# A change to a kernel

A Trainium2 kernel in raw Bass. Each change is traced through the code before it is run; then its result is given, and at the end why.

## The inputs

From the reference program:

~~~python
D_MODEL = 1024
BATCH = 1
SEQ = 256
DEPTH = 2
DEC_BATCH = 8
DEC_SEQ = 4
PAST_LEN = 2048
PAGE_SIZE = 128
N_MIXERS = 2
N_CONV_LAYERS = (DEPTH + N_MIXERS - 1) // N_MIXERS
N_RET_LAYERS = DEPTH // N_MIXERS
CONV_DIM = D_MODEL
CONV_WIDTH = 3
RET_HEADS = 4
RET_DK = D_MODEL // RET_HEADS
RET_DV = 2 * RET_DK
RET_CHUNK = 128
ROPE_BASE = 10000.0
N_MEM = 256
XA_HEADS = 4
XA_DIM = D_MODEL // XA_HEADS
XA_WIDTH = XA_HEADS * XA_DIM
N_GROUPS = 4
EXPERTS_PER_GROUP = 8
N_EXPERTS = N_GROUPS * EXPERTS_PER_GROUP
TOP_K_IN_GROUP = 2
EXPERT_FF = 256
EPS = 1e-6
CONV_MIX_W = 3 * CONV_DIM
CONV_IN = CONV_MIX_W + XA_WIDTH
CONV_OUT_IN = CONV_DIM + XA_WIDTH
RET_MIX_W = 2 * RET_HEADS * RET_DK + 2 * RET_HEADS * RET_DV
RET_IN = RET_MIX_W + XA_WIDTH
RET_OUT_IN = RET_HEADS * RET_DV + XA_WIDTH
kernel_name = 'hybrid_conv_retention_hmoe_step'
_drawn_inputs = setup_inputs
def setup_inputs(seed: int = 0) -> dict:
    key = jax.random.key(seed)
    ks = jax.random.split(key, 24)
    f32 = jnp.float32
    def nrm(k, shape, scale):
        return jax.random.normal(k, shape, f32) * scale
    return {
        'x_prompt': nrm(ks[0], (BATCH, SEQ, D_MODEL), 1.0),
        'x_sample': nrm(ks[1], (DEC_BATCH, DEC_SEQ, D_MODEL), 1.0),
        'state_conv': nrm(ks[2], (N_CONV_LAYERS, DEC_BATCH, CONV_WIDTH - 1, CONV_DIM), 1.0),
        'state_ret': nrm(ks[3], (N_RET_LAYERS, DEC_BATCH, RET_HEADS, RET_DK, RET_DV), 0.25),
        'cache_mem_k': nrm(ks[4], (DEPTH, DEC_BATCH, N_MEM, XA_HEADS, XA_DIM), 1.0),
        'cache_mem_v': nrm(ks[5], (DEPTH, DEC_BATCH, N_MEM, XA_HEADS, XA_DIM), 1.0),
        'mem_prompt': nrm(ks[6], (BATCH, N_MEM, D_MODEL), 1.0),
        'norm_mix': 1.0 + nrm(ks[7], (DEPTH, D_MODEL), 0.02),
        'norm_ffn': 1.0 + nrm(ks[8], (DEPTH, D_MODEL), 0.02),
        'mem_norm': 1.0 + nrm(ks[9], (DEPTH, D_MODEL), 0.02),
        'w_mem_kv': nrm(ks[10], (DEPTH, D_MODEL, 2 * XA_WIDTH), D_MODEL ** -0.5),
        'conv_w_in': nrm(ks[11], (N_CONV_LAYERS, D_MODEL, CONV_IN), D_MODEL ** -0.5),
        'conv_w': nrm(ks[12], (N_CONV_LAYERS, CONV_WIDTH, CONV_DIM), CONV_WIDTH ** -0.5),
        'conv_w_out': nrm(ks[13], (N_CONV_LAYERS, CONV_OUT_IN, D_MODEL), CONV_OUT_IN ** -0.5),
        'ret_w_in': nrm(ks[14], (N_RET_LAYERS, D_MODEL, RET_IN), D_MODEL ** -0.5),
        'ret_gn': 1.0 + nrm(ks[15], (N_RET_LAYERS, RET_HEADS * RET_DV), 0.02),
        'ret_w_out': nrm(ks[16], (N_RET_LAYERS, RET_OUT_IN, D_MODEL), RET_OUT_IN ** -0.5),
        'moe_w_group': nrm(ks[17], (DEPTH, D_MODEL, N_GROUPS), D_MODEL ** -0.5),
        'moe_w_router': nrm(ks[18], (DEPTH, D_MODEL, N_EXPERTS), D_MODEL ** -0.5),
        'moe_w_gate_up': nrm(ks[19], (DEPTH, N_EXPERTS, D_MODEL, 2 * EXPERT_FF), D_MODEL ** -0.5),
        'moe_w_down': nrm(ks[20], (DEPTH, N_EXPERTS, EXPERT_FF, D_MODEL), EXPERT_FF ** -0.5),
        'final_norm': 1.0 + nrm(ks[21], (D_MODEL,), 0.02),
    }
def setup_inputs(seed=0):
    import zlib
    import numpy as np
    out = dict(_drawn_inputs(seed))
    spreads = {}
    factors = {'mem_norm': 2.768, 'ret_gn': 3.099, 'final_norm': 2.752}
    for name, (base, spread) in spreads.items():
        noise = np.random.default_rng([zlib.crc32(name.encode()), seed]).standard_normal(out[name].shape)
        drawn = base * np.exp(spread * noise) if base else spread * noise
        out[name] = __import__('jax').numpy.asarray(drawn.astype(out[name].dtype))
    for name, factor in factors.items():
        out[name] = (out[name] * factor).astype(out[name].dtype)
    return out
~~~

## The kernel

This version passes the check below. Parts that the changes do not touch are left out, as marked.

~~~python
from contextlib import ExitStack
import numpy as np
import concourse.bass as bass
from concourse import mybir
F32 = mybir.dt.float32
I32 = mybir.dt.int32
U32 = mybir.dt.uint32
ALU = mybir.AluOpType
ACT = mybir.ActivationFunctionType
AX = mybir.AxisListType
P = 128
D = 1024
# ... lines 13 to 15 left out
T = TP + TD
# ... lines 17 to 20 left out
FF = 256
NE, NG = 32, 4
EPG = NE // NG
EPS = 1e-6
SLOT = 4096
R = 7
SPILL = 6
FILL = 1
CAP = 32
PASSES = -(-T // CAP)
PK = 4
PACKS = NE // PK
SPILL_PE = {"picked": 1, "turned": 2, "gate_up": 3, "gates_turned": 4, "act_turned": 5, "rows": 6}
SPILL_DVE = {"began": 1, "selected": 2, "gated": 3, "x_out": 7, "xt_out": 9, "gates_out": 10, "silu": 11, "act": 12,
             "actT_out": 13, "rows_out": 15, "added": 23}
STEP_PE, STEP_DVE = 14, 22
FIRST = ((0, 2), (2, 4), (4, 8))
PIECE = (0, 0, 1, 1, 2, 2, 2, 2)
BIG = 3.0e38
BLK = [(0, 128), (128, 128), (256, 32)]
# ... lines 41 to 47 stand in the diff
        out += [("gu", (l, i, c)) for c in range(4)]
        if l == 0 and i in MEMORY_IN:
            out.append(("kv1", MEMORY_IN[i]))
        out += [("dn", (l, i, n)) for n in range(2)]
    return out
HOLD = 3
RIN_BLOCKS = (2, 3, 5, 6, 8, 9, 11, 12)
SEQ_B = ([("rin", 0)]
         + [x for h in range(H) for x in [("rin", 3 * h + c) for c in (1, 2, 3)] + [("st", 2 * h + f) for f in range(2)]]
         + [("rin", 13)]
         + [("kc1", c) for c in range(4)] + [("vc1", c) for c in range(4)] + [("rout", c) for c in range(6)])
SEQ = SEQ_A + pack_sequence(0) + SEQ_B + pack_sequence(1)
EXTRA = {("gu", (0, 1, 1)): 0, ("gu", (0, 1, 2)): 4, ("gu", (1, 1, 1)): 1, ("gu", (1, 1, 2)): 2, ("gu", (1, 1, 3)): 3,
         ("gu", (0, 0, 3)): 5, ("gu", (1, 0, 3)): 6,
         ("dn", (1, 2, 1)): 8, ("gu", (1, 3, 0)): 9, ("dn", (0, 2, 1)): 10,
         ("dn", (0, 2, 0)): 11}
# ... lines 64 to 70 stand in the diff
                                      (("gu", (1, 1, 3)), 0), (("gu", (1, 1, 3)), 1)),
                  ("dn", (1, 1, 0)): ((("gu", (1, 1, 2)), 0), (("gu", (1, 0, 3)), 1)),
                  ("dn", (1, 1, 1)): ((("gu", (1, 0, 3)), 2), (("gu", (1, 0, 3)), 3), (("gu", (1, 0, 3)), 4)),
                  ("gu", (1, 3, 1)): ((("dn", (1, 2, 1)), 0), (("gu", (1, 3, 0)), 0))}
BY_HALVES = {("gu", (0, 1, 3)): 0, ("dn", (1, 1, 0)): 1}
HELD_BEFORE = {("dn", (1, 2, 1)): ("gu", (1, 1, 1)), ("gu", (1, 3, 0)): ("gu", (1, 1, 2)),
               ("dn", (0, 2, 1)): ("gu", (0, 1, 1)), ("dn", (0, 2, 0)): ("gu", (0, 1, 2))}
SPLIT = ("gu", (1, 2, 0))
RING = [name for name in SEQ if name not in EXTRA]
for held in range(HOLD + 1):
    RING.insert(RING.index(("rin", 0)) + 1 + R * held, ("held", held))
AT = {name: n for n, name in enumerate(RING)}
LOADS = {name: sum(1 for m in range(n % R, n + 1, R) if RING[m][0] != "held") for n, name in enumerate(RING)}
SPILL_AT = {("dn", (l, PACKS - 1, 1)): l for l in range(2)}
def constant_columns():
    cols = [("ident", P), ("ones", P), ("tri", P), ("cos", T), ("sin", T),
            ("decay", H * 2 * P), ("dmask", TD), ("inner", H * NS), ("tail", 2 * H), ("kvm", 2 * H), ("fold", P),
            ("neghalf", 3), ("thr", PASSES - 1), ("slots", CAP)]
    at, out = 0, {}
    for n, w in cols:
# ... lines 91 to 103 left out
def build(nc, a):
    with ExitStack() as ctx:
# ... lines 106 to 108 left out
        def S(name):
            if name not in sems:
                sems[name] = ctx.enter_context(nc.semaphore(name))
            return sems[name]
# ... lines 113 to 115 left out
        xT_ = sb("xT", KD * T)
# ... lines 117 to 119 left out
        bank = [ctx.enter_context(nc.psum_tensor(f"bank{i}", [P, 512], F32)) for i in range(8)]
        def C(name, rows=P):
            o, w = CC[name]
            return cst[0:rows, o:o + w]
# ... lines 124 to 126 left out
        def ar(off, n):
            return arena[:, off:off + n]
        def v3(ap, k):
            return ap.rearrange("p (k t) -> p k t", k=k)
        def v4(ap, o, k):
            return ap.rearrange("p (o k n) -> p o k n", o=o, k=k)
        HM1, KTO, VO, SQO, CATO, PHO, QMO = 0, 2048, 4096, 6144, 8448, 15360, 18688
        xT, hT = v3(xT_[:, :], KD), v3(hT_[:, :], KD)
# ... lines 135 to 142 left out
        qx = v3(ar(PHO, 8 * T), 8)
# ... lines 144 to 151 left out
        kept = v3(ar(PHO + 2752, T), 2)
        u_sb = v3(ar(PHO + 2752 + T, T), 2)
# ... lines 154 to 157 left out
        zr = v3(ar(PHO, 4 * T), 4)
        kept_r, u_r, rot2 = v3(ar(PHO + 4 * T, T), 2), v3(ar(PHO + 5 * T, T), 2), ar(PHO + 6 * T, T)
        full = [ar(SQO + 576 + 306 * i, 306) for i in range(2)]
        yc = [ar(SQO + 1188 + 288 * i, T) for i in range(2)]
        stc = v3(ar(PHO + 2304, 128), 8)
        cvp = v3(ar(PHO + 2432, 16), 8)
        cvs = v3(ar(PHO + 2448, 128), 8)
# ... lines 165 to 168 left out
        qTh, kTh = v3(ar(PHO, 576), 2), v3(ar(PHO + 576, 576), 2)
        vtok = v3(ar(PHO + 2304, 1024), 2)
        s1, on = v3(ar(HM1, 1024), 2), v3(ar(HM1 + 1024, 1024), 2)
        ktail, ST = v3(ar(SQO, 512), 2), ar(SQO + 512, 384)
        rot = ar(SQO + 896, 288)
        dec = CATO + 16 * T
        early = v3(ar(CATO + 2048, KD * T), KD)
        cosr, sinr = ar(SQO + 1184, T), ar(SQO + 1472, T)
        vdec, odec, ocr = ar(dec, 512), ar(dec + 512, 512), ar(dec + 1024, 512)
        kvar = [ar(dec + 1536 + 256 * i, 256) for i in range(2)]
        STd = ar(dec + 2048, TD)
        th = [ar(SQO + 1184 + 288 * i, T) for i in range(2)]
        bn6, mv, gv = small[:, 36:48], small[:, 48:52], small[:, 52:56]
        idle = small[0:1, 62:63]
        nrm = ar(PHO + 2752, 576)
        ms, rstd = nrm[:, 0:288], nrm[:, 288:576]
        ro = [PHO]
        def rt(n, dt=F32):
            x = ar(ro[0], n)
            ro[0] += n
# ... lines 189 to 202 stand in the diff
        cmx, cgt, npf = rt(1), rt(PASSES - 1), rt(1)
        rk = v3(rt(3 * NE), 3)
        router = rt(576)
        wr_sb, lpart = router[:, 0:288], router[:, 288:576]
        ms3, rstd3 = rt(3), rt(3)
        npass = small[:, 60:62].bitcast(I32)
        ROUTE = 1728
        assert ro[0] <= PHO + ROUTE and PHO + ROUTE + 3072 <= 20992
        XGO = CATO + 2048 + SLOT
        htok_ = v3(ar(PHO + ROUTE, 2048), 2)
        htok = [htok_[:, b, :] for b in range(2)]
        htok3 = ar(PHO + ROUTE + 2048, 256)
        yo_, xg_ = [ar(CATO + o, 1024) for o in (2048, 4096)], [ar(CATO + o, 1024) for o in (3072, 5120)]
        onehot = ar(SQO, 3 * P).rearrange("p (b c s) -> p b c s", b=3, c=PK)
        gated = ar(SQO + 384, 3 * P).rearrange("p (b c s) -> p b c s", b=3, c=PK)
        onehot_m, gated_m = v3(ar(SQO, 3 * P), 3), v3(ar(SQO + 384, 3 * P), 3)
        act_, tg = ar(SQO + 768, FF), ar(SQO + 1024, FF)
        actT = v3(ar(SQO + 1280, FF), 2)
        GT = ar(SQO + (KD - 1) * T, T)
# ... lines 222 to 229 left out
        def beside(name):
            half, waves = SLOT // 2, CC["cos"][0]
            return {0: (ar(CATO, half), ar(CATO + 4608, 1536), ar(CATO + 4096, 512)),
# ... lines 233 to 236 left out
                    5: (ar(PHO + ROUTE + 2304, 1536), ar(KTO + 1024, 1024), ar(SQO + 768, 1536)),
# ... lines 238 to 243 left out
        def first_half():
            waves = CC["cos"][0]
            return ar(PHO + ROUTE + 2304, 1536), cst[:, waves + 1088:waves + 1600]
# ... lines 247 to 272 left out
        def wait_used(eng, name):
            k, c = name
            if k in ("gu", "dn"):
                l, i, part = c
                eng.wait_ge(S("gu_sum" if k == "gu" else "y_sum"), (4 if k == "gu" else 2) * (PACKS * l + i) + part + 1)
                return
            sem, v = {"kv0": ("kv_sum", 2 * (c + 1)), "kv1": ("kv_sum", 8 + 2 * (c + 1)),
# ... lines 280 to 311 left out
        def out_mixed(i, what, c):
            return OUT_FIRST[i] + OUT_ORDER[i][(what, c)]
        def tile_done(i, o):
            if o >= 4:
                return out_mixed(i, "tile", o)
            return out_mixed(i, "x21" if o < 2 else "x12", OUT_CHUNKS[i] - 2)
        def projected(i, c, p):
            return (0, 7 * 3 + 4, 7 * 3 + 4 + 7 * 5 + 4)[i] + 7 * c + p
        OUT_PRODUCT = {"p7": 1, "p1": 2, "p2": 3, "p6": 4, "p5": 5, "p4": 6, "p3": 7}
        def out_summed(i, what, c):
            return (0, 3 * 3 + 5 * len(RIN_BLOCKS))[i] + 3 * c + {"s3": 1, "s1": 2, "s4": 3}[what]
        def out_kept(i, c):
            return (CIN_KEPT, CIN_KEPT + 3 + 3 * len(RIN_BLOCKS))[i] + c + 1
        def out_quarter(i, c, q):
            return v4(slot(AT[(("cout", "rout")[i], c)] % R)[:, q * quarter:(q + 1) * quarter], 2, 4)
        def out_turned(i, b):
            at = ((CATO + 16 * T, KTO), (SQO, PHO + ROUTE, CATO))[i][b]
            return [v3(ar(at + 2 * T * n, 2 * T), 4) for n in range(4)]
        def out_banks():
            return [v3(bank[b][:, 0:T], 2) for b in (3, 2, 1, 4)]
# ... lines 332 to 338 stand in the diff
            return RIN_FIRST + 4 + 5 * RIN_BLOCKS.index(c) + ("c11", "u3", "c22", "c21", "c12").index(what) + 1
        def rin_kept(what, c):
            return CIN_KEPT + 3 + 3 * RIN_BLOCKS.index(c) + ("p1", "u2", "p5").index(what) + 1
        def rin_summed(what, c):
            return 3 * 3 + 5 * RIN_BLOCKS.index(c) + {"s3": 1, "s2": 3, "s1": 4, "s4": 5}[what]
        def rin_quarter(c, q):
            w = slot(AT[("rin", c)] % R)[:, q * quarter:(q + 1) * quarter]
            return [v3(w[:, 512 * o:512 * o + 512], 4) for o in range(2)]
        def rin_whole(c, q):
            return slot(AT[("rin", c)] % R)[:, q * quarter:(q + 1) * quarter]
        def quad_banks(h):
            return bank[4:8] if h == H - 1 else bank[0:4]
        def block_banks(c):
            return [v3(bank[b][:, 0:T], 2) for b in ((0, 1, 7, 4) if c % 3 == 2 else (0, 1, 2, 3))]
        def cin_quarter(c, q):
            return v4(slot(AT[("cin", c)] % R)[:, q * quarter:(q + 1) * quarter], 2, 4)
        def cin_banks(c):
            return [v3(bank[4 * (c % 2) + n][:, 0:T], 2) for n in range(4)]
        @block.sync
        def _(sp):
# ... lines 359 to 365 left out
            def source(name):
                k, c = name
                if k in ("kv0", "kv1"):
# ... lines 369 to 371 left out
                if k in ("gu", "dn"):
                    l, i, part = c
                    return a[k][((4 if k == "gu" else 2) * (PACKS * l + i)) + part]
                return a[k][c]
            def spill(L):
                sp.wait_ge(S(f"npass{L}"), 1)
                more = sp.value_load(npass[0:1, L:L + 1], min_val=0, max_val=PASSES - 1)
                with sp.If(more > 0):
                    sp.wait_ge(S("y_added"), KD * PACKS * (L + 1))
                    with sp.Fori(0, more) as p:
                        with sp.Fori(0, PACKS) as i:
                            sp.wait_ge(S(f"spill_dve{L}"), p * (STEP_DVE * PACKS) + i * STEP_DVE + SPILL_DVE["began"])
                            for j in range(SPILL):
                                src = a["gu"][bass.ds(i * 4 + (L * 4 * PACKS + j), 1)] if j < 4 else \
                                    a["dn"][bass.ds(i * 2 + (L * 2 * PACKS + j - 4), 1)]
# ... lines 387 to 435 left out
            for name in RING:
                for other, part in PARTS_AHEAD_OF.get(name, ()):
                    load_part(other, part)
                if name == ("gu", (1, 0, 0)):
# ... lines 440 to 470 left out
        def _(pe):
# ... lines 472 to 509 left out
            def attention(i):
# ... lines 511 to 531 left out
                def turn(q):
# ... lines 533 to 537 left out
                    for mb in range(2):
                        mm = pe.transpose(bank[3 + q % 2][:, mb * P:(mb + 1) * P], Pm[q % 2][:, mb * P:(mb + 1) * P],
                                          C("ident"))
# ... lines 541 to 592 left out
                for dt in range(2):
                    mm = pe.transpose(bank[0][:, dt * P:(dt + 1) * P], od[:, dt * P:(dt + 1) * P], C("ident"))
# ... lines 595 to 648 left out
            def partial_logits(i, k):
# ... lines 650 to 653 left out
                pe.matmul(bank[6][0:NG + NE, 0:T], wr[:, k, :], xT[:, k, :], start=(k == 0), stop=(k == KD - 2),
                          skip_group_check=True).then_inc(S("partial"), 1)
            def turn_scaled(i, k):
                if k >= 2:
                    pe.wait_ge(S("htok_out"), KD * i + k - 1)
                for b in range(2):
                    mm = pe.transpose(bank[5 + 2 * (k % 2)][:, b * P:(b + 1) * P], xT[:, k, b * P:(b + 1) * P],
                                      C("ident"))
# ... lines 662 to 665 left out
            def decode_rows(half):
                for g in range(4):
                    mm = pe.matmul(bank[5 + 2 * half][32 * g:32 * g + 32, 2 * P:3 * P], xT[:, 2 * g + half, TP:T],
                                   C("ident"), start=True, stop=True, skip_group_check=True)
                mm.then_inc(S("h_turned"), 1)
            def token_sums(k):
                for b in range(2):
                    pe.matmul(token_bank[:, b:b + 1], sq[:, k, b * P:(b + 1) * P], C("ones")[:, 0:1],
                              start=(k == 0 and b == 0), stop=(k == KD - 1), skip_group_check=True)
                for g in range(4):
                    mm = pe.matmul(token_bank[32 * g:32 * g + 32, 2:3], sq[:, k, TP:T], C("ones")[:, 0:1],
                                   start=False, stop=(k == KD - 1), skip_group_check=True)
                return mm
            def partial_sums(i):
                E = NG + NE
                pe.wait_ge(S("squares_added"), 2 * i + 3)
                pe.wait_ge(S("mixing"), tile_done(i, 4 + TOKEN_TILE))
                token_sums(0)
                pe.wait_ge(S("partial_out"), i + 1)
# ... lines 685 to 700 stand in the diff
                    pe.matmul(bank[3][:, :], C("ident"), xT_[:, 0:512], start=True, stop=True)
                pe.wait_ge(S("htok_out"), KD * (i + 1))
                pe.wait_ge(S("chosen"), 2 * i + 1)
                ranks = v3(bank[5][:, 0:4 * NE], 4)
                pe.matmul(ranks[:, 0:2, :], C("tri"), M[:, 0:2, :], start=True, stop=False, skip_group_check=True)
                pe.matmul(ranks[:, 1:3, :], C("ones"), M[:, 0:1, :].to_broadcast([P, 2, NE]), start=False,
                          stop=False, skip_group_check=True)
                pe.matmul(ranks[:, 2, :], C("ones"), M[:, 1, :], start=False, stop=False, skip_group_check=True)
                for g in range(4):
                    pe.matmul(ranks[32 * g:32 * g + 32, 2, :], C("tri", TD)[:, 0:TD], M[0:TD, 2, :], start=False,
# ... lines 711 to 717 stand in the diff
                                   stop=(bb == 2), skip_group_check=True)
                mm.then_inc(S("counted"), 1)
            def picked_decode():
                for m in range(4):
                    r = slice(32 * m, 32 * m + 32)
                    pe.matmul(bank[X_BANKS[m]][:, 0:256], onehot_m[r, 2, :], htok3[r, :], start=True, stop=False,
                              skip_group_check=True)
            def picked_prompt(m):
                for b in range(2):
                    mm = pe.matmul(bank[X_BANKS[m]][:, 0:256], onehot_m[:, b, :], htok[b][:, m * 256:(m + 1) * 256],
                                   start=False, stop=(b == 1), skip_group_check=True)
                return mm
            def gate_up_landed(L, i, c):
                name = ("gu", (L, i, c))
                if name in EXTRA:
                    pe.wait_ge(*beside_in(name))
                    return blocks(beside(name))
                if name in BY_HALVES:
                    pe.wait_ge(S(f"front_half{L}"), 16)
# ... lines 737 to 740 left out
            def down_landed(L, i, n):
                name = ("dn", (L, i, n))
# ... lines 743 to 773 left out
            def turn_gates():
                for b, (t0, n) in enumerate(BLK):
                    mm = pe.transpose(bank[7][:, t0:t0 + n], gated_m[0:n, b, :], C("ident", n)[:, 0:n])
                return mm
            def turn_act():
                for f in range(2):
                    mm = pe.transpose(bank[3][:, f * P:(f + 1) * P], act_[:, f * P:(f + 1) * P], C("ident"))
                return mm
            def turn_picked(n, src):
                for k in range(4):
                    mm = pe.transpose(bank[n][:, k * P:(k + 1) * P], src[:, (4 * n + k) * P:(4 * n + k + 1) * P],
                                      C("ident"))
                return mm
            def spread(L, o, b):
                return pe.matmul(bank[b][:, 0:T], yo_[L][:, o * P:(o + 1) * P], GT, start=True, stop=True)
            def experts(L):
                def pick(i):
                    pe.wait_ge(S("selected"), PACKS * L + i + 1)
                    if i >= 2:
                        pe.wait_ge(S("y_out_a"), PACKS * L + i - 1)
                        pe.wait_ge(S("y_out_d"), PACKS * L + i - 1)
# ... lines 795 to 805 stand in the diff
                        if o == 0:
                            pe.wait_ge(S("y_out_a"), PACKS * L + i + 1)
                        if o == 0 and i:
                            pe.wait_ge(S("y_added"), KD * PACKS * L + KD * i)
                        if o == 4:
                            pe.wait_ge(S("y_out_d"), PACKS * L + i + 1)
                        if o == 6 and L == 1 and i == PACKS - 1:
                            pe.wait_ge(S("y_out_a"), 2 * PACKS + 1)
                        if o == 1 and i != PACKS - 2:
                            pe.wait_ge(S("actT_out"), PACKS * L + min(i + 2, PACKS))
                        if o >= 3:
                            pe.wait_ge(S("y_added"), KD * PACKS * L + KD * i + o - 2)
                        spread(L, o, SPREAD[i == PACKS - 2][o % 3]).then_inc(S("spread"), 1)
                def last_quarters():
                    i = PACKS - 1
                    pe.wait_ge(S("last_half"), 16)
                    down_quarter(0, slot(AT[RING[-1]] % R)).then_inc(S("y_sum"), 1)
                    down_quarter(1, landed(pe, RING[-1])).then_inc(S("y_sum"), 1)
                    combine(i, (4, 5))
                    pe.wait_ge(S("squares_added"), 6)
                    final_sums((0,), "squared", KD * NORM["final"])
# ... lines 827 to 834 stand in the diff
                        more = pe.value_load(npass[0:1, L:L + 1], min_val=0, max_val=PASSES - 1)
                    if i >= 2:
                        pe.wait_ge(S("y_added"), KD * PACKS * L + KD * (i - 1))
                    for c in range(4):
                        if c < 2:
                            pe.wait_ge(S("xt_out_a"), 4 * (PACKS * L + i) + 2 * c + 2)
                        if c == 2:
                            pe.wait_ge(S("xt_out_d"), PACKS * L + i + 1)
                        if c == 2 and i == PACKS - 1:
                            combine(i - 1, range(0, 5))
# ... lines 845 to 850 stand in the diff
                        pick(i + 1)
                    if i == 0:
                        pe.wait_ge(S(f"npass{L}"), 1)
                    if L == 0 and i in MEMORY_IN:
                        j = 2 * MEMORY_IN[i]
                        if j:
                            pe.wait_ge(S("kv1_out"), j)
                        memory_kv(1, j)
                        memory_kv(1, j + 1)
                    pe.wait_ge(S("gated"), PACKS * L + i + 1)
                    if i:
                        pe.wait_ge(S("gt_out"), PACKS * L + i)
                    turn_gates().then_inc(S("gt_turned"), 1)
                    if L == 0 and i in MEMORY_IN:
                        pe.wait_ge(S("kv1_out"), 2 * MEMORY_IN[i] + 2)
                    pe.wait_ge(S("act_ready"), PACKS * L + i + 1)
                    turn_act().then_inc(S("act_turned"), 1)
                    if i and i < PACKS - 1:
                        combine(i - 1)
                    if i + 1 < PACKS:
                        turn_x(i + 1)
# ... lines 872 to 879 left out
                with pe.If(more > 0):
                    pe.wait_ge(S("y_added"), KD * PACKS * L + KD * PACKS)
                    with pe.Fori(0, more) as p:
                        with pe.Fori(0, PACKS) as i:
                            it = p * PACKS + i
                            pe.wait_ge(S(f"spill_dve{L}"), it * STEP_DVE + SPILL_DVE["selected"])
                            picked_decode()
                            for m in range(4):
                                mm = picked_prompt(m)
                            mm.then_inc(S(f"spill_pe{L}"), 1)
                            pe.wait_ge(S(f"spill_dve{L}"), it * STEP_DVE + SPILL_DVE["x_out"])
                            turn_picked(0, xg_x)
                            turn_picked(1, xg_x).then_inc(S(f"spill_pe{L}"), 1)
# ... lines 893 to 1081 left out
            def keys_and_scores(h):
# ... lines 1083 to 1085 left out
                for c in range(2):
                    for dt in range(2):
                        mm = pe.transpose(bank[7][:, (2 * c + dt) * P:(2 * c + dt + 1) * P],
                                          kTh[:, dt, c * P:(c + 1) * P], C("ident"))
# ... lines 1090 to 1105 left out
                for dt in range(2):
                    for j in range(4):
                        mm = pe.matmul(bank[5][32 * j:32 * j + 32, dt * P:(dt + 1) * P], kTh[:, dt, dec_t],
                                       C("ident"), start=True, stop=True, skip_group_check=True)
# ... lines 1110 to 1143 left out
            def turn_outputs(h):
                for c in range(2):
                    pe.wait_ge(S("r_normed"), 2 * h + c + 1)
                    for e in range(4):
                        mm = pe.transpose(bank[5 + c][:, e * P:(e + 1) * P], on[:, c, e * P:(e + 1) * P], C("ident"))
# ... lines 1149 to 1162 left out
            def last_drained(c, o):
# ... lines 1164 to 1166 left out
                if o == 2:
                    pe.wait_ge(S("r_normed"), 9)
                    pe.wait_ge(S("d_state"), 16 * H)
                    for e in range(4):
                        mm = pe.transpose(bank[7][:, e * P:(e + 1) * P], on[:, 0, e * P:(e + 1) * P], C("ident"))
# ... lines 1172 to 1181 left out
        def _(act):
# ... lines 1183 to 1202 left out
            def keep_out(i):
                top, side, third, fifth = out_banks()
                for c in range(OUT_CHUNKS[i] - 1):
# ... lines 1206 to 1208 left out
                    act.activation(out_u[i], top, ACT.Copy).then_inc(S("kept"), 1)
            def residual_squares(i):
                keep_out(i)
                for k in range(KD):
                    if k:
                        rows_out(i, k - 1)
                    if k == KD - 1:
                        act.wait_ge(S("partial"), (KD - 1) * (i + 1))
                        act.activation(lpart[0:NG + NE, :], bank[6][0:NG + NE, 0:T], ACT.Copy) \
# ... lines 1218 to 1284 left out
            def route(i):
# ... lines 1286 to 1294 left out
                for b in range(3):
                    act.activation(g4[:, b, :], lg4[:, b, :], ACT.Exp, bias=ng[:, b:b + 1],
                                   scale=rstd3[:, b:b + 1], accum_out=gs[:, b:b + 1]).then_inc(S("gate_exps"), 1)
                act.wait_ge(S("gate_maxima"), 2 * i + 2)
                for b in range(3):
                    act.activation(e8[:, b, :], em8[:, b, :], ACT.Exp, bias=ne[:, b:b + 1],
                                   scale=rstd3[:, b:b + 1], accum_out=es[:, b:b + 1]).then_inc(S("gate_exps"), 1)
            def experts(L):
                xg, yo = xg_[L], yo_[L]
                def picked_out(i):
                    for m in (0, 2):
                        act.wait_ge(S("x_picked"), 4 * PACKS * L + 4 * i + m + 1)
                        act.activation(xg[:, m * 256:(m + 1) * 256], bank[X_BANKS[m]][:, 0:256], ACT.Copy) \
                           .then_inc(S("xg_out_a"), 1)
                def turned_out(i):
                    act.wait_ge(S("xg_turned"), 2 * PACKS * L + 2 * i + 1)
                    for k in range(4):
                        act.activation(xgT[:, k, :], bank[0][:, k * P:(k + 1) * P], ACT.Copy,
                                       scale=G(f"ffn{L}")[:, k:k + 1]).then_inc(S("xt_out_a"), 1)
                picked_out(0)
                turned_out(0)
                for i in range(PACKS):
# ... lines 1317 to 1321 left out
                    if i + 1 < PACKS:
                        picked_out(i + 1)
                    if L == 0 and i in MEMORY_IN:
                        memory_ahead(2 * MEMORY_IN[i], 2 * MEMORY_IN[i] + 1)
# ... lines 1326 to 1329 left out
                    if i + 1 < PACKS:
                        turned_out(i + 1)
# ... lines 1332 to 1435 left out
        def _(dve):
# ... lines 1437 to 1535 left out
            def residual(i):
                V_(dve.memset(lg4, 0.0))
                top, side, third, fifth = out_banks()
                for c in range(OUT_CHUNKS[i] - 1):
# ... lines 1540 to 1557 left out
                    dve.tensor_tensor(out_u[i], out_u[i], third, ALU.add).then_inc(S("mixing"), 1)
                    dve.wait_ge(S("mixing"), out_mixed(i, "w", c))
                    dve.tensor_tensor(both, both, out_u[i].unsqueeze(2).to_broadcast([P, 2, 2, half_t]), ALU.add) \
# ... lines 1561 to 1584 left out
            def route(i):
                dve.wait_ge(S("logits"), i + 1)
                V_(dve.tensor_reduce(gmax, rlg, AX.X, ALU.max))
                V_(dve.tensor_tensor(pen, rlg, gmax.unsqueeze(2).to_broadcast([P, 3, NG]), ALU.is_equal))
                V_(dve.scalar_tensor_tensor(out=pen, in0=C("slots")[:, 0:NG].unsqueeze(1).to_broadcast([P, 3, NG]),
                                            scalar=-float(NE + 1), in1=pen, op0=ALU.add, op1=ALU.mult))
                V_(dve.tensor_reduce(gf, pen, AX.X, ALU.min))
                V_(dve.tensor_tensor(pen, pen, gf.unsqueeze(2).to_broadcast([P, 3, NG]), ALU.not_equal))
                V_(dve.scalar_tensor_tensor(out=lem, in0=pen.unsqueeze(3).to_broadcast([P, 3, NG, EPG]), scalar=-BIG,
                                            in1=rle.rearrange("p b (g e) -> p b g e", g=NG),
                                            op0=ALU.mult, op1=ALU.add))
                lemf = lem.rearrange("p b g e -> p b (g e)")
                for b in range(3):
                    dve.max(em8[:, b, :], lemf[:, b, :]).then_inc(S("top"), 1)
                for b in range(3):
                    dve.wait_ge(S("top"), 3 * i + b + 1)
                    ins = dve.max_index(ei8[:, b, :], em8[:, b, :], lemf[:, b, :])
                V_(ins)
                V_(dve.tensor_scalar(ef, ei8[:, :, 0:2], 1.0, None, ALU.add))
                V_(dve.tensor_tensor(oh, C("slots").unsqueeze(1).unsqueeze(1).to_broadcast([P, 3, 2, NE]),
                                     ef.unsqueeze(3).to_broadcast([P, 3, 2, NE]), ALU.is_equal))
                dve.tensor_tensor(M, oh[:, :, 0, :], oh[:, :, 1, :], ALU.add).then_inc(S("chosen"), 1)
                dve.tensor_copy(lg4[:, 0:2, :], rlg[:, 0:2, :])
                dve.tensor_copy(lg4[0:TD, 2, :], rlg[0:TD, 2, :]).then_inc(S("chosen"), 1)
                dve.wait_ge(S("chosen"), 2 * i + 1)
                dve.wait_ge(S("ranks"), i + 1)
                ranks = v3(bank[5][:, 0:4 * NE], 4)
                dve.scalar_tensor_tensor(out=rk[:, 0:2, :], in0=ranks[:, 0:2, :], scalar=1.0, in1=M[:, 0:2, :],
                                         op0=ALU.add, op1=ALU.mult)
# ... lines 1614 to 1625 stand in the diff
                V_(dve.tensor_tensor(fr, pe2[:, :, 0], pe2[:, :, 1], ALU.add))
                V_(dve.tensor_tensor(fr, fr, gs, ALU.mult))
                V_(dve.reciprocal(fr, fr))
                V_(dve.tensor_scalar(fr, fr, 0.5, None, ALU.mult))
                V_(dve.tensor_tensor(pe2, pe2, fr.unsqueeze(2).to_broadcast([P, 3, 2]), ALU.mult))
                for k in range(2):
                    V_(dve.tensor_tensor(prod[:, :, k, :], oh[:, :, k, :],
                                         pe2[:, :, k].unsqueeze(2).to_broadcast([P, 3, NE]), ALU.mult))
                V_(dve.tensor_tensor(Gm, prod[:, :, 0, :], prod[:, :, 1, :], ALU.add))
            def passes_known(i):
                dve.wait_ge(S("counted"), i + 1)
                V_(dve.tensor_reduce(cmx[0:1, :], bank[4][0:1, 0:NE], AX.X, ALU.max))
                V_(dve.tensor_scalar(cgt[0:1, :], C("thr")[0:1, :], cmx[0:1, 0:1], None, ALU.is_lt))
                V_(dve.tensor_reduce(npf[0:1, :], cgt[0:1, :], AX.X, ALU.add))
                dve.tensor_copy(npass[0:1, i:i + 1], npf[0:1, :]).then_inc(S(f"npass{i}"), 1)
            def chosen_slots(e):
                return dve.tensor_tensor(onehot, C("slots").unsqueeze(1).unsqueeze(1).to_broadcast([P, 3, PK, CAP]),
                                         rk[:, :, bass.ds(e, PK)].unsqueeze(3).to_broadcast([P, 3, PK, CAP]),
                                         ALU.is_equal)
            def slot_gates(e):
# ... lines 1646 to 1652 left out
                return dve.tensor_tensor(xT[:, o, :], xT[:, o, :], bank[b][:, 0:T], ALU.add)
            def gained_rows(L, n, dst):
                g = G(f"ffn{L}")[:, 4 * n:4 * n + 4].unsqueeze(2).to_broadcast([P, 4, P])
                return dve.tensor_tensor(dst[:, 4 * n:4 * n + 4, :], v3(bank[n][:, :], 4), g, ALU.mult)
            def experts(L):
                xg, yo = xg_[L], yo_[L]
                def select(i):
                    chosen_slots(PK * i).then_inc(S("selected"), 1)
                def gates(i):
                    dve.wait_ge(S("selected"), PACKS * L + i + 1)
                    slot_gates(PK * i).then_inc(S("gated"), 1)
                def picked_out(i):
                    for m in (1, 3):
                        dve.wait_ge(S("x_picked"), 4 * PACKS * L + 4 * i + m + 1)
                        dve.tensor_copy(xg[:, m * 256:(m + 1) * 256], bank[X_BANKS[m]][:, 0:256]).then_inc(S("xg_out_d"), 1)
                def turned_out(i):
                    dve.wait_ge(S("xg_turned"), 2 * PACKS * L + 2 * i + 2)
                    gained_rows(L, 1, xgT).then_inc(S("xt_out_d"), 1)
                def add_pack(i, part=range(KD)):
                    for o in part:
# ... lines 1673 to 1682 stand in the diff
                for i in range(PACKS):
                    if i == PACKS - 1:
                        dve.wait_ge(S(f"npass{L}"), 1)
                        more = dve.value_load(npass[0:1, L:L + 1], min_val=0, max_val=PASSES - 1)
                    if i == PACKS - 1:
                        add_pack(i - 1)
                    dve.wait_ge(S("tanh"), PACKS * L + i + 1)
                    silu_up(lambda ins: V_(ins)).then_inc(S("act_ready"), 1)
                    if i + 1 < PACKS:
                        picked_out(i + 1)
                    dve.wait_ge(S("act_turned"), PACKS * L + i + 1)
                    dve.tensor_copy(actT, v3(bank[3][:, 0:FF], 2)).then_inc(S("actT_out"), 1)
                    if i and i < PACKS - 1:
                        add_pack(i - 1)
                    if i + 1 < PACKS:
                        turned_out(i + 1)
                        dve.wait_ge(S("gt_turned"), PACKS * L + i + 1)
                        gates(i + 1)
                    if i + 2 < PACKS:
                        dve.wait_ge(S("gated"), PACKS * L + i + 2)
# ... lines 1703 to 1718 left out
                with dve.If(more > 0):
                    dve.wait_ge(S("y_added"), KD * PACKS * L + KD * PACKS)
                    dve.memset(cmx[0:1, :], 0.0).then_inc(S(f"spill_dve{L}"), 1)
                    with dve.Fori(0, more) as p:
                        dve.tensor_scalar(rk, rk, -float(CAP), None, ALU.add).then_inc(S(f"spill_shift{L}"), 1)
                        with dve.Fori(0, PACKS) as i:
# ... lines 1725 to 1727 left out
                            dve.wait_ge(S(f"spill_dve{L}"), it * STEP_DVE + SPILL_DVE["selected"])
# ... lines 1729 to 2017 left out
        def _(pool):
# ... lines 2019 to 2036 left out
            def route(i):
# ... lines 2038 to 2041 left out
                for c in range(OUT_CHUNKS[i] - 1):
                    other_sums(i, c)
                    if c == 0:
                        pool.wait_ge(S("router_in"), 16 * (i + 1))
                        pool.tensor_tensor(v3(wr_sb, KD), v3(wr_sb, KD),
                                           G(f"ffn{i}").unsqueeze(2).to_broadcast([P, KD, NG + NE]), ALU.mult) \
# ... lines 2048 to 2127 left out
def constants():
# ... lines 2129 to 2134 left out
    put("ident", np.eye(P))
# ... lines 2136 to 2163 left out
def lay_out(x):
# ... lines 2165 to 2199 left out
    o["wr"] = np.ascontiguousarray(w.reshape(2, KD, P, NG + NE).transpose(0, 2, 1, 3).reshape(2, P, KD * 36))
    o["gu"] = np.ascontiguousarray(x["moe_w_gate_up"].reshape(2, PACKS, PK, 4, 2, P, 2 * FF)
# ... lines 2202 to 2205 left out
    o["dn"] = w.reshape(4 * PACKS, P, SLOT)
# ... lines 2207 to 2230 left out
~~~

## The check

Each version is built for the chip and then run in the instruction-level simulator with its race detector on. The run must end, and the outputs must be finite and agree with the reference within bounds. A version can fail by a data race, a semaphore race, a deadlock, NaN or inf, wrong values, a read of memory that it has not written, or a refusal by the build. The simulator fills memory that was never written with NaN and refuses most reads of bytes that still belong to an earlier tile.

## Change 1, to the kernel above

~~~diff
--- before.py
+++ after.py
@@ -41,7 +41,7 @@
 LOGG = [float(np.log1p(-np.exp2(-5.0 - h))) for h in range(H)]
 SEQ_A = ([("kv0", c) for c in range(4)] + [("cin", c) for c in range(8)] + [("kc0", c) for c in range(4)]
          + [("vc0", c) for c in range(4)] + [("cout", c) for c in range(4)])
-MEMORY_IN = {1: 0, 2: 1, 4: 2, 5: 3}
+MEMORY_IN = {2: 0, 4: 1, 5: 2, 6: 3}
 def pack_sequence(l):
     out = []
     for i in range(PACKS):
@@ -64,7 +64,7 @@
 PARTS_AHEAD_OF = {("dn", (0, 0, 0)): ((("gu", (0, 1, 2)), 0), (("gu", (0, 0, 3)), 0)),
                   ("gu", (0, 1, 0)): ((("gu", (0, 1, 1)), 0), (("gu", (0, 1, 1)), 1)),
                   ("gu", (0, 1, 3)): ((("gu", (0, 0, 3)), 1), (("gu", (0, 1, 2)), 1)),
-                  ("kv1", 0): ((("gu", (0, 0, 3)), 2), (("gu", (0, 1, 1)), 2)),
+                  ("dn", (0, 1, 0)): ((("gu", (0, 0, 3)), 2), (("gu", (0, 1, 1)), 2)),
                   ("gu", (0, 3, 0)): ((("dn", (0, 2, 1)), 0), (("dn", (0, 2, 1)), 1),
                                       (("dn", (0, 2, 0)), 0), (("dn", (0, 2, 0)), 1)),
                   ("gu", (1, 0, 0)): ((("gu", (1, 1, 1)), 0), (("gu", (1, 1, 1)), 1), (("gu", (1, 0, 3)), 0),
@@ -189,14 +189,15 @@
             return x if dt == F32 else x.bitcast(dt)
         rlx = v3(bank[0][:, 0:120], 3)
         rlg, rle = rlx[:, :, 0:NG], rlx[:, :, NG:NG + NE]
+        lem = rt(96).rearrange("p (b g e) -> p b g e", b=3, g=NG)
+        pen, ef, gf = v3(rt(12), 3), v3(rt(6), 3), rt(3)
+        ro[0] = PHO + 256
         em8, e8 = (v3(rt(24), 3) for _ in range(2))
         ei8 = v3(rt(24, U32), 3)
         g4, lg4 = v3(rt(12), 3), v3(rt(12), 3)
-        gmax, gf, ng, ne, gs, es, fr = (rt(3) for _ in range(7))
-        pen = v3(rt(12), 3)
-        lem = rt(96).rearrange("p (b g e) -> p b g e", b=3, g=NG)
-        ef, pe2, idxf = (v3(rt(6), 3) for _ in range(3))
-        assert ro[0] == PHO + 243
+        gmax, ng, ne, gs, es, fr = (rt(3) for _ in range(6))
+        pe2 = v3(rt(6), 3)
+        assert ro[0] == PHO + 376
         oh = rt(192).rearrange("p (b k e) -> p b k e", b=3, k=2)
         prod = rt(192).rearrange("p (b k e) -> p b k e", b=3, k=2)
         M, Gm = v3(rt(96), 3), v3(rt(96), 3)
@@ -332,7 +333,7 @@
         LAST_BANKS = (1, 4, 2, 3)
         TOKEN_TILE = 0
         token_bank = bank[LAST_BANKS[TOKEN_TILE]]
-        out_u = (v3(ar(PHO + 2752 + T, T), 2), v3(ar(PHO + 243, T), 2))
+        out_u = (v3(ar(PHO + 2752 + T, T), 2), v3(ar(PHO + 376, T), 2))
         def rin_count(c, p):
             return sum(7 if d in RIN_BLOCKS else 4 for d in range(c)) + p
         def rin_mixed(what, c):
@@ -685,16 +686,21 @@
                 for b, (t0, n) in enumerate(BLK):
                     pe.matmul(bank[0][0:n, 40 * b:40 * b + E], lpart[0:E, t0:t0 + n], C("ident", E)[:, 0:E],
                               start=(b == 0), stop=False, skip_group_check=True)
+            def fill(out, n):
+                pe.matmul(out[:, 0:n], C("ident"), xT_[:, 0:n], start=True, stop=True)
             def last_sums(i):
                 E, k = NG + NE, KD - 1
                 wr = v3(wr_sb, KD)
+                fill(bank[4], 384)
                 pe.wait_ge(S("mixing"), tile_done(i, k))
                 for b, (t0, n) in enumerate(BLK):
                     mm = pe.matmul(bank[0][0:n, 40 * b:40 * b + E], xT[:, k, t0:t0 + n], wr[:, k, :],
                                    start=False, stop=True, skip_group_check=True)
                 mm.then_inc(S("logits"), 1)
+                fill(bank[4], 128)
                 pe.wait_ge(S("squared"), KD * NORM[f"ffn{i}"] + KD)
                 token_sums(k).then_inc(S("ffn_sums"), 1)
+                fill(bank[4], 128)
                 turn_scaled(i, k)
             def route(i):
                 for _ in range(FILL):
@@ -711,7 +717,8 @@
                               stop=True, skip_group_check=True)
                 pe.matmul(ranks[:, 3, :], C("fold", TD), M[0:TD, 2, :], start=False, stop=True,
                           skip_group_check=True).then_inc(S("ranks"), 1)
-                pe.matmul(bank[3][:, :], C("ident"), xT_[:, 0:512], start=True, stop=True)
+                for _ in range(2):
+                    fill(bank[3], 448)
             def count_chosen():
                 for bb, (t0, n) in enumerate(BLK):
                     mm = pe.matmul(bank[4][:, 0:NE], C("ones", n), M[0:n, bb, :], start=(bb == 0),
@@ -795,11 +802,20 @@
                     picked_decode()
                     for m in range(4):
                         picked_prompt(m).then_inc(S("x_picked"), 1)
+                def turn_half(i, n):
+                    pe.wait_ge(S("xg_out_a"), 2 * PACKS * L + 2 * i + n + 1)
+                    pe.wait_ge(S("xg_out_d"), 2 * PACKS * L + 2 * i + n + 1)
+                    turn_picked(n, xg_[L]).then_inc(S("xg_turned"), 1)
                 def turn_x(i):
                     for n in range(2):
-                        pe.wait_ge(S("xg_out_a"), 2 * PACKS * L + 2 * i + n + 1)
-                        pe.wait_ge(S("xg_out_d"), 2 * PACKS * L + 2 * i + n + 1)
-                        turn_picked(n, xg_[L]).then_inc(S("xg_turned"), 1)
+                        turn_half(i, n)
+                def first_rows():
+                    pe.wait_ge(S("selected"), PACKS * L + 1)
+                    picked_decode()
+                    for m in range(3):
+                        picked_prompt(m).then_inc(S("x_picked"), 1)
+                    turn_half(0, 0)
+                    picked_prompt(3).then_inc(S("x_picked"), 1)
                 def combine(i, part=range(KD)):
                     pe.wait_ge(S("gt_out"), PACKS * L + i + 1)
                     for o in part:
@@ -827,8 +843,7 @@
                     combine(i, (6, 7))
                     final_sums(range(4, KD), "squared", KD * NORM["final"]).then_inc(S("final_sum"), 1)
                 pe.wait_ge(S("htok_scaled"), 3 * (L + 1))
-                pick(0)
-                turn_x(0)
+                first_rows()
                 for i in range(PACKS):
                     if i == PACKS - 1:
                         pe.wait_ge(S(f"npass{L}"), 1)
@@ -845,6 +860,8 @@
                         if c == 3 and i == PACKS - 1:
                             combine(i - 1, range(5, KD))
                         gate_up_chunk(c, gate_up_landed(L, i, c), xgT).then_inc(S("gu_sum"), 1)
+                        if i == 0 and c == 0:
+                            turn_half(0, 1)
                     if i == 0:
                         count_chosen()
                     if i + 1 < PACKS:
@@ -1614,12 +1631,13 @@
                 V_(dve.tensor_copy(M[:, 2, :], ranks[:, 3, :]))
                 V_(dve.scalar_tensor_tensor(out=rk[:, 2, :], in0=ranks[:, 2, :], scalar=1.0, in1=M[:, 2, :],
                                             op0=ALU.add, op1=ALU.mult))
-            def gates_known(i):
+            def maxima_known(i):
                 dve.wait_ge(S("rstd_tok"), i + 1)
                 dve.scalar_tensor_tensor(out=ng, in0=gmax, scalar=-1.0, in1=rstd3, op0=ALU.mult, op1=ALU.mult) \
                    .then_inc(S("gate_maxima"), 1)
                 dve.scalar_tensor_tensor(out=ne, in0=em8[:, :, 0], scalar=-1.0, in1=rstd3, op0=ALU.mult, op1=ALU.mult) \
                    .then_inc(S("gate_maxima"), 1)
+            def gates_known(i):
                 dve.wait_ge(S("gate_exps"), 6 * i + 6)
                 V_(dve.reciprocal(es, es))
                 V_(dve.tensor_tensor(pe2, e8[:, :, 0:2], es.unsqueeze(2).to_broadcast([P, 3, 2]), ALU.mult))
@@ -1673,10 +1691,11 @@
                         dve.wait_ge(S("spread"), KD * PACKS * L + KD * i + o + 1)
                         add_rows(o, SPREAD[i == PACKS - 2][o % 3]).then_inc(S("y_added"), 1)
                 select(0)
+                maxima_known(L)
+                picked_out(0)
+                turned_out(0)
                 gates_known(L)
                 gates(0)
-                picked_out(0)
-                turned_out(0)
                 dve.wait_ge(S("gated"), PACKS * L + 1)
                 select(1)
                 passes_known(L)
~~~

### Trace

1. The hunks, in order.
 - `MEMORY_IN` moves memory products from packs 1,2,4,5 to 2,4,5,6.
 - `PARTS_AHEAD_OF` re-keys two part loads from `("kv1", 0)` to `("dn", (0, 1, 0))`.
 - Router scratch is re-laid from PHO, with a jump to PHO+256 and an assert at PHO+376; `idxf` goes.
 - `out_u[1]` moves from PHO+243 to PHO+376.
 - `fill` writes bank 4 three times in `last_sums`, and bank 3 twice in `route`.
 - `turn_x` splits into `turn_half`; `first_rows` replaces `pick(0)` and `turn_x(0)`; `turn_half(0, 1)` follows gate/up chunk 0.
 - `gates_known` splits off `maxima_known`; the DVE copies rows out before `gates_known`.

2. Ring. With pack 1 free of memory, RING in layer 0 runs gu000, gu001, gu002, dn000, dn001, gu010, gu013, then dn010, because gu003, gu011 and gu012 are in EXTRA. Before, `kv1 0` stood eighth. Is any part load late? `load_part` runs in the body for the eighth name either way, so the SP queue position of the two parts is the same. The ring length is unchanged, so slots of `rin`, `rout` and layer 1 keep their numbers.

3. Use order. In pack 2 the sequence is gu, kv1 0, dn; PE runs four gate/up chunks, then `memory_kv(1, 0)` and `memory_kv(1, 1)`, then down. Packs 4, 5, 6 take kv1 1, 2, 3 with j = 2, 4, 6 and wait `kv1_out` at j. The counts stay consecutive, since j comes from `MEMORY_IN[i]`. In pack 6, PE waits `kv1_out` 8 before `turn_act`. Could pack 6 meet the other SPREAD set? `combine(6)`, the one with `i == PACKS - 2`, runs in pack 7, after that wait. The body of `memory_kv` is left out; printed waits are the same for all packs from 2 on.

4. Router layout. `lem` 0..96, `pen` ..108, `ef` ..114, `gf` ..117. From 256: `em8` 280, `e8` 304, `ei8` 328, `g4` 340, `lg4` 352, six threes 370, `pe2` 376. The assert holds. Then `oh` 568, `prod` 760, `M` 856, `Gm` 952. T is 288 and CAP 32, so PASSES is 9: `cmx`, `cgt`, `npf` take 10 to 962, `rk` 1058, `router` 1634, `ms3` and `rstd3` 1640. That is below ROUTE = 1728, so the second assert holds too.

5. Does a moved buffer meet another live one? `out_u[1]` spans 376..664, over `oh` and `prod`, which are first written in `route` after the residual; the early memset of `lg4` at 340..352 is outside it. `wr_sb` and `lpart` move from 925..1501 to 1058..1634; in tiles of 288 both ranges touch qx tiles 3, 4 and 5 only. `lg4` moves from tile 0 to tile 1 of qx or qTh, two halves of the same head's 256-wide contraction. `out_u[1]` now also touches kTh; its writer, ACT in `keep_out`, reads a bank that PE fills in the output projection, behind the head's key products in PE order. Some readers are left out, so this rests on the phases printed. No printed line uses `idxf`.

6. Bank 4 fills. LAST_BANKS puts output tile 5 in bank 4. Could the first fill, issued before `tile_done(i, k)`, meet DVE still adding tile 5? Before it PE passed `partial_out`, which follows seven `partial` increments; `partial_logits` for k = 5 reads `xT[:, 5, :]`, so its DVE write, the one that reads bank 4, must be ordered ahead of that matmul. PE is behind it in order. The next reader of bank 4 is `passes_known`, which waits `counted`, after `count_chosen` restarts the bank with `start=(bb == 0)`. The fills read xT columns 0..383, tiles 0 and 1, while tile 7 (2016..2303) is the one pending. Widths 384 and 448 fit 512 fp32. Legal and ordered.

7. Bank 3 fills. The replaced matmul wrote the same bank at the same place with 512 columns; two of 448 by the same engine add no other party. `turn_act` follows in PE order, and each piece uses `start=True`.

8. `first_rows`, L = 0. `picked_decode` starts all four X banks; m = 0, 1, 2 raise `x_picked` to 3. `turn_half(0, 0)` waits `xg_out_a` 1 (m = 0, ACT) and `xg_out_d` 1 (m = 1, DVE), needing `x_picked` 1 and 2: both met. It reads columns 0..511, exactly those two. It writes bank 0. Could bank 0 be X_BANKS[2] or [3], still open? The former `turn_x` wrote bank 0 after the same two counts, with m = 2 and 3 possibly unread, so the passing version could not have those there. `picked_prompt(3)` then adds with `start=False`; the Trainium skill's PSUM page says a `first_mm` clears only its own bank and quadrants, so bank 0's transposes leave that sum's bits alone.

9. Chain onward. ACT copies m = 2 at `x_picked` 3, then at `xg_turned` 1 writes four `xt_out_a`. DVE copies m = 3 at `x_picked` 4, then waits `xg_turned` 2. PE's chunk 0 waits `xt_out_a` 2, then `turn_half(0, 1)` waits both `xg_out` at 2, met, and raises `xg_turned` to 2. DVE writes `xt_out_d` 1, which chunk 2 awaits. No cycle among these. L = 1 shifts counts by 32, 16, 32 and 8 respectively.

10. Does bank 1, written between chunks 0 and 1, hold the gate/up sum? Chunk 0 in any pack waits only on ACT's bank 0 copies, while DVE may still be reading bank 1, so the passing version cannot accumulate there. Its earlier role as `token_bank` ended before `rstd_tok`, on which DVE waits in `maxima_known` before the row copies this half needs.

11. DVE order. `select(0)`, `maxima_known`, `picked_out(0)`, `turned_out(0)`, `gates_known`, `gates(0)`. ACT's `route` needs `gate_maxima` 2i+2, given by `maxima_known`, so ACT reaches its own `picked_out(0)`; leaving that in `gates_known` would have been a cycle, and the split avoids it. `gate_exps` 6i+6 comes before ACT's row copies. `select(1)` still follows `picked_out(0)`, hence `x_picked` 4, so onehot is not overwritten under PE. `pick(1)` waits `selected` 2, which DVE reaches after `xt_out_d`, without needing PE's chunk 2. `passes_known` waits `counted`, issued before `pick(1)`.

12. Could a weight load for chunk 0 depend on `gated`, which now comes later? The load waits are left out; nothing printed ties a load to it. `act_`, `tg` and `GT`, over gu003's part 2 at SQO+768..2304, are still written after chunk 3 by data flow.

13. Weighing. No printed line gives a fault. The riskiest new access is `fill(bank[4], 384)` before `tile_done(i, 7)`, closed by `pe.wait_ge(S("partial_out"), i + 1)`, behind the product over tile 5. What remains is the moved scratch against left-out readers and hidden load waits; a race there would be the failure. The forecast is a pass.

Verdict before the run: it passes the check (chance of passing: 82 in 100).

### Result

The version passed the check.

## Why change 1 passed

A near version deadlocked:

~~~text
DeadlockException: Deadlock detected!
simulate(): machine quiescent with 17 timeline(s) still parked — deadlock:
  core 0 I-147: parked on SemWait { wait: SyncWait { sync_type: semaphore, id: 131, ant_name: Some("gu_sum"), wait_mode: sem_ge_imm, wait_value: Some(1), wait_reg: None }, receive_overhead_ns: 0 }
  core 0 I-1832: parked on SemWait { wait: SyncWait { sync_type: semaphore, id: 187, ant_name: Some("xg_out_a"), wait_mode: sem_ge_imm, wait_value: Some(1), wait_reg: None }, receive_overhead_ns: 12 }
[cut]
~~~

From that version to this one:

~~~diff
--- before.py
+++ after.py
@@ -1632,5 +1632,5 @@
                 V_(dve.scalar_tensor_tensor(out=rk[:, 2, :], in0=ranks[:, 2, :], scalar=1.0, in1=M[:, 2, :],
                                             op0=ALU.add, op1=ALU.mult))
-            def gates_known(i):
+            def maxima_known(i):
                 dve.wait_ge(S("rstd_tok"), i + 1)
                 dve.scalar_tensor_tensor(out=ng, in0=gmax, scalar=-1.0, in1=rstd3, op0=ALU.mult, op1=ALU.mult) \
@@ -1638,4 +1638,5 @@
                 dve.scalar_tensor_tensor(out=ne, in0=em8[:, :, 0], scalar=-1.0, in1=rstd3, op0=ALU.mult, op1=ALU.mult) \
                    .then_inc(S("gate_maxima"), 1)
+            def gates_known(i):
                 dve.wait_ge(S("gate_exps"), 6 * i + 6)
                 V_(dve.reciprocal(es, es))
@@ -1691,4 +1692,5 @@
                         add_rows(o, SPREAD[i == PACKS - 2][o % 3]).then_inc(S("y_added"), 1)
                 select(0)
+                maxima_known(L)
                 picked_out(0)
                 turned_out(0)
~~~

The easiest place to break was the early start of pack 0: `first_rows` puts `turn_half(0, 0)` ahead of `picked_prompt(3)`, so PE needs ACT's first row copy before it gives the fourth `x_picked`.

In the near version `gates_known` still held the `gate_maxima` increments, and the diff puts the row copies ahead of it. DVE's `picked_out(0)` then waits for `x_picked` 4 at m = 3. PE, which gives that, waits in `turn_half` for `xg_out_a` 1. ACT gives that only after `act.wait_ge(S("gate_maxima"), 2 * i + 2)` in its `route` (the order of its calls is left out; that moving these increments alone ended the deadlock bears it out). DVE has not issued those increments: a cycle of three engines.

The message shows I-1832 parked on `xg_out_a` at 1, which matches PE's wait. I-147, on `gu_sum` at 1, is likely the load queue waiting for chunk 0, a consequence. The cut text would likely name the DVE and ACT waits.

`maxima_known(L)` before `picked_out(0)` breaks the cycle, and `gates_known` keeps the `gate_exps` wait and the gate arithmetic, after the copies. The rule comes from the code and the message: an in-order engine must issue the increments that a peer needs before it blocks on something downstream of that peer's wait for them.

The trace in hindsight. The forecast was right. Step 11 decided it: it named the split and said that "leaving that in `gates_known` would have been a cycle", which is the near version's deadlock. Steps 8 and 9 supply the other two sides, `xg_out_a` 1 and `x_picked` 4. Three details are false, none of which touches the verdict. Step 3 says that the printed waits are the same for all packs from 2 on, but pack 7 also waits `npass` and runs `combine(i - 1, ...)` between its chunks; no memory product falls there. Step 5 has `prod` first written in `route`, but `gates_known` writes it, later still. Step 10 says that chunk 0 waits only on ACT's copies, but from pack 2 on PE also waits `y_added` before it; DVE raises that count before its read of bank 1 for that pack, so the argument stands. Recounted: the asserts at 376 and 1640 under 1728, `router` at 1058..1634, xT tile 7 at 2016..2303, and layer 1 shifts of 32, 16, 32 and 8 all hold.

Left-out lines carry part of step 3 (`memory_kv`), step 5 (readers of the moved scratch), step 6 (the wait in `partial_logits`), step 10 (`rstd_tok`), step 11 (ACT's call order) and step 12 (load waits). The pass settles those doubts for the simulator only; a chip was not run.

To carry over. When one engine's row copies are moved ahead of its gate arithmetic, list the increments in the block now delayed and check that no engine needs them before it can feed those copies; here `gate_maxima` had to stay in front.
